# A change to a kernel

A Trainium2 kernel in Tile. Each change is traced through the code before it is run; then its result is given, and at the end why.

## The inputs

From the reference program:

~~~python
D_MODEL = 1024
BATCH = 1
SEQ = 2048
DEPTH = 2
CHUNK = 64
HEAD_DIM = 64
D_MIX = D_MODEL
A_WIDTH = D_MIX // 4
R_WIDTH = 3 * D_MIX // 8
F_WIDTH = 3 * D_MIX // 8
A_GROUPS = A_WIDTH // HEAD_DIM
R_HEADS = R_WIDTH // HEAD_DIM
F_HEADS = F_WIDTH // HEAD_DIM
A_BLOCK = 128
Q_BLOCK = 128
ROPE_THETA = 10000.0
EPS = 1e-6
A_COLS = 3 * A_WIDTH
R_COLS = 4 * R_WIDTH
F_COLS = 4 * F_WIDTH + F_HEADS
D_IN = A_COLS + R_COLS + F_COLS
kernel_name = "hybrid_gmlp_retention_fox_block"
_drawn_inputs = setup_inputs
def setup_inputs(seed: int = 0) -> dict:
    key = jax.random.key(seed)
    ks = jax.random.split(key, 9)
    f32 = jnp.float32
    x = jax.random.normal(ks[0], (BATCH, SEQ, D_MODEL), f32)
    pre_gain = 1.0 + 0.02 * jax.random.normal(ks[1], (DEPTH, D_MODEL), f32)
    post_gain = 1.0 + 0.02 * jax.random.normal(ks[2], (DEPTH, D_MODEL), f32)
    w_in = jax.random.normal(ks[3], (DEPTH, D_MODEL, D_IN), f32) * (D_MODEL ** -0.5)
    b_forget = 3.0 + 0.5 * jax.random.normal(ks[4], (DEPTH, F_HEADS), f32)
    a_norm_gain = 1.0 + 0.02 * jax.random.normal(ks[5], (DEPTH, A_GROUPS, HEAD_DIM), f32)
    a_spatial_w = jax.random.normal(ks[6], (DEPTH, A_GROUPS, A_BLOCK, A_BLOCK), f32) * (A_BLOCK ** -0.5)
    a_spatial_b = 1.0 + 0.02 * jax.random.normal(ks[7], (DEPTH, A_GROUPS, A_BLOCK), f32)
    w_out = jax.random.normal(ks[8], (DEPTH, D_MIX, D_MODEL), f32) * (D_MIX ** -0.5)
    return {"x": x, "pre_gain": pre_gain, "post_gain": post_gain, "w_in": w_in,
            "b_forget": b_forget, "a_norm_gain": a_norm_gain, "a_spatial_w": a_spatial_w,
            "a_spatial_b": a_spatial_b, "w_out": w_out}
def setup_inputs(seed=0):
    import zlib
    import numpy as np
    out = dict(_drawn_inputs(seed))
    spreads = {}
    factors = {}
    for name, (base, spread) in spreads.items():
        noise = np.random.default_rng([zlib.crc32(name.encode()), seed]).standard_normal(out[name].shape)
        drawn = base * np.exp(spread * noise) if base else spread * noise
        out[name] = __import__('jax').numpy.asarray(drawn.astype(out[name].dtype))
    for name, factor in factors.items():
        out[name] = (out[name] * factor).astype(out[name].dtype)
    return out
~~~

## The kernel

This version passes the check below. Parts that the changes do not touch are left out, as marked.

~~~python
from contextlib import ExitStack
import numpy as np
import concourse.bass as bass
import concourse.tile as tile
from concourse import mybir
from concourse._compat import with_exitstack
from concourse.masks import make_identity
F32 = mybir.dt.float32
F32R = mybir.dt.float32r
AF = mybir.ActivationFunctionType
ALU = mybir.AluOpType
AX = mybir.AxisListType
PSUM = bass.MemoryType.PSUM
DRAM = bass.MemoryType.DRAM
P = 128
SEQ = 2048
DM = 1024
NT = SEQ // P
KT = DM // P
HD = 64
NSB = 4
EPS = 1e-6
BIG = 1e30
NU = 29
LEAD = 19
PRE = 18
TLEAD = 3
ON_POOL = ((3,), (5,), (5, 8), (5, 8, 11, 14))
FW = 2
NS = 3
ORDER = 'ltesv'
EMAX = 3
QA = 4
OL = 10
OE = 18
OW = 22
OD = 3
OP = 3
OPRE = 5
class Background:
    def __init__(self):
        self.active = []
    def add(self, gen):
        try:
            next(gen)
            self.active.append(gen)
        except StopIteration:
            pass
    def tick(self):
        for gen in list(self.active):
            try:
                next(gen)
            except StopIteration:
                self.active.remove(gen)
    def drain(self):
        while self.active:
            self.tick()
def wait(n):
    for _ in range(n):
        yield
@with_exitstack
def trunk(ctx, tc, a, out):
    nc = tc.nc
    mm = nc.tensor.matmul
    depth = a["w_in"].shape[0]
    const = ctx.enter_context(tc.tile_pool(name="const", bufs=1))
    dram = ctx.enter_context(tc.tile_pool(name="dram", bufs=1, space=DRAM))
    ps = ctx.enter_context(tc.tile_pool(name="ps", bufs=1, space=PSUM))
    big = ctx.enter_context(tc.tile_pool(name="big", bufs=4))
    tp = ctx.enter_context(tc.tile_pool(name="tp", bufs=2))
    up = ctx.enter_context(tc.tile_pool(name="up", bufs=NU))
    ctx.enter_context(tc.manual_schedule())
    bg = Background()
    def U(name, dt=F32):
        return up.tile([P, 1024], dt, name=name, tag="u")
    BANKS = {"S": (512, NS), "B": (512, 6 - NS), "D": (512, 2)}
    def bank(name, tag):
        n, bufs = BANKS[tag]
        return ps.tile([P, n], F32, name=name, tag=tag, bufs=bufs)
    def big_tile(name, dt=F32):
        return big.tile([P, KT, 512], dt, name=name, tag="big")
    def small(name, shape, bufs=4):
        return tp.tile(shape, F32, name=name, tag=name, bufs=bufs)
    def heads(ap):
        return ap.rearrange("p (h d) -> p h d", d=HD)
    ident = const.tile([P, P], F32, name="ident")
    make_identity(nc, ident)
    causal = const.tile([P, 512], F32, name="causal")
    nc.gpsimd.memset(causal, 0.0)
    nc.gpsimd.affine_select(out=causal[:, 384:512], in_=causal[:, 384:512], pattern=[[-1, P]], compare_op=ALU.is_ge,
                            fill=BIG, base=0, channel_multiplier=1)
    mhalf = const.tile([P, 2], F32, name="mhalf")
    nc.vector.memset(mhalf, -0.5)
    def load_const(name, shape, src):
        t = const.tile(shape, F32, name=name)
        nc.sync.dma_start(out=t, in_=src)
        return t
    def bcast(src, n, tag):
        t = const.tile([P, n], F32, name=tag, tag=tag)
        nc.sync.dma_start(out=t, in_=src.partition_broadcast(P))
        return t
    def load_gain(src):
        t = U("gain")
        nc.sync.dma_start(out=t, in_=src.partition_broadcast(P))
        return t
    def load_x(src):
        x = U("x")
        nc.sync.dma_start(out=x, in_=src)
        return x
    def rstd_of(pieces, junk):
        ss = small("ss", [P, 2])
        rs = small("rs", [P, 1])
        for i, (ap, c) in enumerate(pieces):
            nc.scalar.activation(out=junk[:, c], in_=ap, func=AF.Square, accum_out=ss[:, i:i + 1])
        sm = ss[:, 0:1]
        if len(pieces) == 2:
            nc.gpsimd.tensor_tensor(out=rs, in0=ss[:, 0:1], in1=ss[:, 1:2], op=ALU.add)
            sm = rs
        nc.gpsimd.tensor_scalar(out=rs, in0=sm, scalar1=1.0 / DM, scalar2=EPS, op0=ALU.mult, op1=ALU.add)
        nc.gpsimd.tensor_tensor(out=rs, in0=rs, in1=mhalf[:, 0:1], op=ALU.pow)
        return rs
    def norm(x, gain, hT, t, lag, tag):
        h = U("h")
        rs = rstd_of([(x, slice(0, DM))], h)
        nc.vector.scalar_tensor_tensor(out=h, in0=x, scalar=rs, in1=gain, op0=ALU.mult, op1=ALU.mult)
        yield from wait(lag)
        for g in range(2):
            pt = bank("pt", tag)
            for k in range(4):
                kk = 4 * g + k
                nc.tensor.transpose(pt[:, k * P:(k + 1) * P], h[:, kk * P:(kk + 1) * P], ident)
            nc.scalar.copy(out=hT[t // 4][:, 4 * g:4 * g + 4, (t % 4) * P:(t % 4 + 1) * P],
                           in_=pt.rearrange("p (k c) -> p k c", c=P))
            if g == 0:
                yield
    def split(src, on_pool=False):
        t = U("HL", F32R)
        n = 1
        for d in src.shape[1:]:
            n *= d
        H, L = t[:, 0:n], t[:, 512:512 + n]
        v = (lambda ap: ap) if len(src.shape) == 2 else (lambda ap: ap.rearrange("p (k c) -> p k c", c=src.shape[2]))
        nc.scalar.copy(out=v(H), in_=src)
        eng = nc.gpsimd if on_pool else nc.vector
        eng.tensor_tensor(out=v(L), in0=src, in1=v(H), op=ALU.subtract)
        return H, L
    def weight_gen(pieces, dst, pool=lambda k: True, ahead=2):
        pend = []
        for k in range(KT + ahead):
# ... lines 150 to 165 left out
    def token_half(hT, t, g):
        return split(hT[t // 4][:, 4 * g:4 * g + 4, (t % 4) * P:(t % 4 + 1) * P])
    def token_split(hT, t):
        return [token_half(hT, t, g) for g in range(2)]
    def in_proj(l, hT, w0, cur, next_norm):
# ... lines 171 to 178 left out
        W = [w0] + [[] for _ in chunks[1:]]
        qk = [[dram.tile([2, 2 * HD + 2, SEQ], F32, name=f"qk{l}{w}{m}") for m in range(3)] for w in range(2)]
        one = U("one")
        nc.gpsimd.memset(one[0:4, :], 1.0)
        for m in range(3):
            for e in range(2):
                nc.sync.dma_start(out=qk[0][m][e, 2 * HD:].rearrange("i (b n) -> (i b) n", b=2), in_=one[0:4, :])
        vscr = dram.tile([SEQ, 6, P], F32, name=f"vscr{l}")
        gscr = [dram.tile([512, 384], F32, name=f"gscr{l}{s}") for s in range(NSB)]
        y = [dram.tile([512, DM], F32, name=f"y{l}{s}") for s in range(NSB)]
        lg = const.tile([P, 6, NT], F32, name="lg", tag="lg")
        bf = bcast(a["b_forget"][l], 6, "bf")
        qbds = tp.tile([P, 2, 2, P], F32, name="qbds", tag="qbds", bufs=1)
        nc.gpsimd.memset(qbds, 0.0)
        def qk_post(which, m, b, z):
            zt = U("zHL", F32R)
            zH, zL = zt[:, 0:512], zt[:, 512:1024]
            if which == 0:
                nc.scalar.activation(out=zH, in_=z, func=AF.Copy, scale=-0.125)
                nc.vector.scalar_tensor_tensor(out=zL, in0=z, scalar=-0.125, in1=zH, op0=ALU.mult, op1=ALU.subtract)
            else:
                nc.scalar.copy(out=zH, in_=z)
                nc.vector.tensor_tensor(out=zL, in0=z, in1=zH, op=ALU.subtract)
            for e in range(2):
                for i, zz in enumerate((zH, zL) if which else (zL, zH)):
                    nc.sync.dma_start(out=qk[which][m][e, i * HD:(i + 1) * HD, b * 512:(b + 1) * 512],
                                      in_=zz[e * HD:(e + 1) * HD, :].bitcast(F32))
        def qk_chunks(hs):
            for which in range(2):
                ci = 2 + which
                for b in range(4):
                    nxt = []
                    wg = None
                    for m in range(3):
                        z = bank("z", "D")
                        c = slice(m * P, (m + 1) * P)
                        if m == 1 and b == 3 and which == 1:
                            bg.add(a_setup())
                        if m == 0 and b == 3:
                            wg = weight_gen(chunks[ci + 1][1], W[ci + 1], lambda k: k % 3 > 0, QA)
                            for _ in range(QA):
                                next(wg)
                        for k in range(KT):
                            wH, wL = W[ci][k]
                            H, L = hs[k]
                            mm(z, lhsT=wH[:, c], rhs=H, start=(k == 0), stop=False)
                            mm(z, lhsT=wH[:, c], rhs=L, start=False, stop=False)
                            mm(z, lhsT=wL[:, c], rhs=H, start=False, stop=(k == KT - 1))
                            if m == 2 and (which, b) != (1, 3):
                                nxt.append(split(hT[(b + 1) % 4][:, k]))
                            elif m == 2 and k == 2:
                                nxt = token_split(hT, 0)
                            if wg and (m == 2 or (k % 4 == 3 and len(W[ci + 1]) < 4)):
                                next(wg, None)
                            bg.tick()
# ... lines 234 to 236 left out
        def v_post(t, z):
            vv = up.tile([P, 6, 2, HD], F32R, name="vv", tag="u")
            zv = heads(z[:, 0:384])
            nc.scalar.copy(out=vv[:, :, 0], in_=zv)
            nc.vector.tensor_tensor(out=vv[:, :, 1], in0=zv, in1=vv[:, :, 0], op=ALU.subtract)
            nc.vector.tensor_tensor(out=lg[:, :, t], in0=z[:, 384:390], in1=bf, op=ALU.add)
            nc.sync.dma_start(out=vscr[t * P:(t + 1) * P].rearrange("p h d -> p (h d)"),
                              in_=vv.rearrange("p h i d -> p (h i d)").bitcast(F32))
            if t == NT - 1:
                yield from cum_forget()
            yield
        def cum_forget():
            lgf = lg.rearrange("p h t -> p (h t)")
            e1 = tp.tile([P, 96], F32, name="e1", tag="at")
            nc.scalar.activation(out=e1, in_=lgf, func=AF.Abs)
            nc.scalar.activation(out=e1, in_=e1, func=AF.Exp, scale=-1.0)
            nc.scalar.activation(out=e1, in_=e1, func=AF.Ln, bias=1.0)
            nc.vector.scalar_tensor_tensor(out=lgf, in0=lgf, scalar=0.0, in1=e1, op0=ALU.min, op1=ALU.subtract)
            yield from wait(16)
            pt = bank("ct", "B")
            nc.tensor.transpose(pt[:96, :P], lgf, ident)
            lt = tp.tile([96, P], F32, name="lt", tag="at")
            nc.scalar.copy(out=lt, in_=pt[:96, :P])
            cs = tp.tile([96, P], F32, name="cs", tag="kT")
            nc.vector.tensor_tensor_scan(out=cs, data0=lt, data1=lt, initial=0.0, op0=ALU.add, op1=ALU.bypass)
            yield from wait(4)
            pt = bank("ct2", "B")
            mm(pt[:96, 0:1], lhsT=tri, rhs=cs[:, P - 1:P])
            off = small("off", [96, 1], bufs=1)
            nc.scalar.copy(out=off, in_=pt[:96, 0:1])
            nc.vector.tensor_scalar(out=cs, in0=cs, scalar1=off, scalar2=None, op0=ALU.add)
            cH = tp.tile([96, P], F32R, name="cH", tag="at")
            cL = tp.tile([96, P], F32R, name="cL", tag="at")
            nc.scalar.copy(out=cH, in_=cs)
            nc.vector.tensor_tensor(out=cL, in0=cs, in1=cH, op=ALU.subtract)
            for h in range(6):
                for i, cc in enumerate((cH, cL)):
                    nc.sync.dma_start(out=qk[1][h // 2][h % 2, 2 * HD + i].rearrange("(t p) -> t p", p=P),
                                      in_=cc[h * NT:(h + 1) * NT, :].bitcast(F32))
        def g_post(t, z):
            th = up.tile([P, 384], F32, name="th", tag="u")
            nc.scalar.activation(out=th, in_=z[:, :384], func=AF.Tanh, scale=0.5)
            nc.vector.scalar_tensor_tensor(out=th, in0=th, scalar=1.0, in1=z[:, :384],
                                           op0=ALU.add, op1=ALU.mult)
            nc.sync.dma_start(out=gscr[t // 4][(t % 4) * P:(t % 4 + 1) * P, :], in_=th)
            yield
        state = {}
        def r_post(m, t, z):
            if t == 0:
                state["s"] = tp.tile([P, P], F32, name="sbd", tag="sbd")
                nc.gpsimd.memset(state["s"], 0.0)
            sbd = state["s"]
            zc = z[:, 0:256].rearrange("p (c d) -> p c d", d=32)
            w3 = up.tile([P, 4, 256], F32, name="w3", tag="u")
            t1, t2, rot = w3[:, 0], w3[:, 1], w3[:, 2]
            half = lambda ap, i: ap.rearrange("p (c s d) -> p c s d", s=2, d=32)[:, :, i]
            bc = lambda tab, n: tab[:, t].unsqueeze(1).to_broadcast([P, n, 32])
            nc.vector.tensor_tensor(out=t1.rearrange("p (c d) -> p c d", d=32), in0=zc, in1=bc(cos, 8), op=ALU.mult)
            nc.vector.tensor_tensor(out=t2.rearrange("p (c d) -> p c d", d=32), in0=zc, in1=bc(sin, 8), op=ALU.mult)
            nc.gpsimd.tensor_tensor(out=half(rot, 0), in0=half(t1, 0), in1=half(t2, 1), op=ALU.subtract)
            nc.gpsimd.tensor_tensor(out=half(rot, 1), in0=half(t1, 1), in1=half(t2, 0), op=ALU.add)
            v = tp.tile([P, P], F32, name="v", tag="v")
            nc.scalar.copy(out=v, in_=z[:, 256:384])
            th = tp.tile([P, P], F32, name="rth", tag="rth")
            nc.scalar.activation(out=th, in_=z[:, 384:512], func=AF.Tanh, scale=0.5)
            g = tp.tile([P, P], F32, name="rg", tag="rg")
            nc.vector.scalar_tensor_tensor(out=g, in0=th, scalar=1.0, in1=z[:, 384:512], op0=ALU.add, op1=ALU.mult)
            kd = tp.tile([P, P], F32, name="kd", tag="kd")
            nc.gpsimd.tensor_tensor(out=heads(kd), in0=heads(rot[:, 128:256]),
                                    in1=kdec[:, 2 * m:2 * m + 2].unsqueeze(2).to_broadcast([P, 2, HD]), op=ALU.mult)
            yield from wait(4)
            pt = bank("pt", "B")
            nc.tensor.transpose(pt[:, 0:P], rot[:, 0:P], ident)
            nc.tensor.transpose(pt[:, P:2 * P], rot[:, P:2 * P], ident)
            kT = tp.tile([P, P], F32, name="kT", tag="kT")
            nc.scalar.copy(out=kT, in_=pt[:, P:2 * P])
            qbd = qbds[:, t % 2]
            nc.scalar.copy(out=qbd[0:HD, 0], in_=pt[0:HD, 0:P])
            nc.scalar.copy(out=qbd[HD:P, 1], in_=pt[HD:P, 0:P])
            qd = tp.tile([P, P], F32, name="qd", tag="qd")
            nc.vector.tensor_tensor(out=qd, in0=pt[:, 0:P], in1=qdec[:, m], op=ALU.mult)
            yield from wait(2)
            sc = bank("sc", "B")
            mm(sc[:, 0:256], lhsT=kT, rhs=qbd.rearrange("p h i -> p (h i)"))
            kv = sc[:, 256:384]
            if t < NT - 1:
                mm(kv, lhsT=kd, rhs=v)
            at = tp.tile([P, 2, P], F32, name="at", tag="at")
            nc.vector.tensor_tensor(out=at, in0=sc[:, 0:256].rearrange("p (h i) -> p h i", i=P),
                                    in1=dmat[:, 2 * m:2 * m + 2], op=ALU.mult)
            o = bank("o", "S")
            mm(o[:, 0:P], lhsT=qd, rhs=sbd, start=True, stop=False)
            yield from wait(2)
            mm(o[:, 0:HD], lhsT=at[:, 0], rhs=v[:, 0:HD], start=False, stop=False)
            mm(o[:, HD:P], lhsT=at[:, 1], rhs=v[:, HD:P], start=False, stop=True)
            if t < NT - 1:
                for e in range(2):
                    r = slice(e * HD, (e + 1) * HD)
                    nc.vector.scalar_tensor_tensor(out=sbd[r, r], in0=sbd[r, r], scalar=sdec[r, m:m + 1],
                                                   in1=kv[r, r], op0=ALU.mult, op1=ALU.add)
            yield
            mv = small("mv", [P, 2, 2])
            for e in range(2):
                bs = small("bs", [P, 6])
                nc.vector.bn_stats(out=bs, in_=o[:, e * HD:(e + 1) * HD])
                nc.vector.bn_aggr(out=mv[:, e], in_=bs)
            hr = small("hr", [P, 2])
            nc.gpsimd.tensor_scalar(out=hr, in0=mv[:, :, 1], scalar1=4.0, scalar2=4.0 * EPS, op0=ALU.mult, op1=ALU.add)
            nc.gpsimd.tensor_tensor(out=hr, in0=hr, in1=mhalf, op=ALU.pow)
            yield from wait(4)
            yr = tp.tile([P, P], F32, name="yr", tag="yr")
            for e in range(2):
                c = slice(e * HD, (e + 1) * HD)
                nc.vector.tensor_scalar(out=yr[:, c], in0=o[:, c], scalar1=mv[:, e, 0:1], scalar2=hr[:, e:e + 1],
                                        op0=ALU.subtract, op1=ALU.mult)
            nc.gpsimd.tensor_tensor(out=yr, in0=yr, in1=g, op=ALU.mult)
            yield
            nc.sync.dma_start(out=y[t // 4][(t % 4) * P:(t % 4 + 1) * P, 256 + m * P:256 + (m + 1) * P], in_=yr)
        def a_setup():
            ws = U("ws")
            wsT = ws[:, 0:512].rearrange("p (g i) -> p g i", g=4)
            ag = ws[:, 512:768]
            wsl = up.tile([P, 512], F32, name="wsl", tag="u")
            nc.sync.dma_start(out=wsl.rearrange("p (g j) -> p g j", g=4), in_=a["a_spatial_w"][l].rearrange("g i j -> i g j"))
            bs2 = const.tile([P, 4], F32, name="bs2", tag="bs2")
            nc.sync.dma_start(out=bs2, in_=a["a_spatial_b"][l].rearrange("g i -> i g"))
            nc.sync.dma_start(out=ag, in_=a["a_norm_gain"][l].rearrange("g d -> (g d)").partition_broadcast(P))
            state["ag"] = ag
            state["ws"] = wsT, bs2
            yield from wait(20)
            pt = bank("pt", "B")
            for gi in range(4):
                c = slice(gi * P, (gi + 1) * P)
                nc.tensor.transpose(pt[:, c], wsl[:, c], ident)
            nc.scalar.activation(out=ws[:, 0:512], in_=pt, func=AF.Copy, scale=0.5)
            for gi in range(4):
                nc.gpsimd.memset(wsT[64:128, gi, 0:64], 0.0)
            nc.gpsimd.tensor_scalar(out=bs2, in0=bs2, scalar1=0.5, scalar2=None, op0=ALU.mult)
        def a_post(m, t, z):
            s, r = divmod(t, 4)
            if r == 0:
                state["vu"] = U("vu")
            vn, ug = (state["vu"][:, i * 512:(i + 1) * 512].rearrange("p (e r d) -> p e r d", e=2, r=4) for i in range(2))
            uv = tp.tile([P, 256], F32, name="uv", tag="at")
            nc.scalar.activation(out=uv, in_=z[:, 0:256], func=AF.Gelu_apprx_tanh)
            th = tp.tile([P, P], F32, name="rth", tag="rth")
            nc.scalar.activation(out=th, in_=z[:, 256:384], func=AF.Tanh, scale=0.5)
            g = tp.tile([P, P], F32, name="rg", tag="rg")
            nc.vector.scalar_tensor_tensor(out=g, in0=th, scalar=1.0, in1=z[:, 256:384], op0=ALU.add, op1=ALU.mult)
            nc.gpsimd.tensor_tensor(out=ug[:, :, r], in0=heads(uv[:, 0:P]), in1=heads(g), op=ALU.mult)
            mv = small("mv", [P, 2, 2])
            for e in range(2):
                bs = small("bs", [P, 6])
                nc.vector.bn_stats(out=bs, in_=uv[:, P + e * HD:P + (e + 1) * HD])
                nc.vector.bn_aggr(out=mv[:, e], in_=bs)
            hr = small("hr", [P, 2])
            nc.gpsimd.tensor_scalar(out=hr, in0=mv[:, :, 1], scalar1=EPS, scalar2=None, op0=ALU.add)
            nc.gpsimd.tensor_tensor(out=hr, in0=hr, in1=mhalf, op=ALU.pow)
            yield from wait(3)
            for e in range(2):
                nc.vector.tensor_scalar(out=vn[:, e, r], in0=uv[:, P + e * HD:P + (e + 1) * HD],
                                        scalar1=mv[:, e, 0:1], scalar2=hr[:, e:e + 1],
                                        op0=ALU.subtract, op1=ALU.mult)
            nc.gpsimd.tensor_tensor(out=vn[:, :, r], in0=vn[:, :, r], in1=heads(state["ag"][:, m * P:(m + 1) * P]), op=ALU.mult)
            if r < 3:
                return
            yield from wait(6)
            wsT, bs2 = state["ws"]
            sc = bank("sc", "B")
            for e in range(2):
                mm(sc[:, e * 256:(e + 1) * 256], lhsT=wsT[:, 2 * m + e], rhs=vn[:, e].rearrange("p r d -> p (r d)"))
            yield
            ya = up.tile([P, 512], F32, name="ya", tag="u")
            for e in range(2):
                nc.vector.scalar_tensor_tensor(
                    out=ya.rearrange("p (r e d) -> p r e d", r=4, e=2)[:, :, e],
                    in0=sc[:, e * 256:(e + 1) * 256].rearrange("p (r d) -> p r d", d=HD),
                    scalar=bs2[:, 2 * m + e:2 * m + e + 1], in1=ug[:, e], op0=ALU.add, op1=ALU.mult)
            nc.sync.dma_start(out=y[s][:, m * P:(m + 1) * P].rearrange("(r p) c -> p r c", p=P),
                              in_=ya.rearrange("p (r c) -> p r c", r=4))
        loads = FoxLoads(l, qk, vscr)
        fx = None
        for ci in (0, 1, 4, 5, 6, 7, 8):
            kind, pieces = chunks[ci]
            n = sum(w for _, w in pieces)
            wg = weight_gen(chunks[ci + 1][1], W[ci + 1]) if ci + 1 < len(chunks) else None
            last = ci == len(chunks) - 1
            if ci == 4:
                cur = qk_chunks(cur)
            for t in range(NT):
                if wg and t >= 3:
                    next(wg, None)
                nxt = []
                z = bank("z", "S" if ci == 0 and t < 2 else "D")
                if ci == 0 and next_norm:
                    next_norm(t)
                for k in range(KT):
                    H, L = cur[k // 4]
                    wH, wL = W[ci][k]
                    c = slice((k % 4) * P, (k % 4 + 1) * P)
                    mm(z[:, :n], lhsT=H[:, c], rhs=wH[:, :n], start=(k == 0), stop=False)
                    mm(z[:, :n], lhsT=H[:, c], rhs=wL[:, :n], start=False, stop=False)
                    mm(z[:, :n], lhsT=L[:, c], rhs=wH[:, :n], start=False, stop=(k == KT - 1))
                    if ci == 1 and t == NT - 1:
                        nxt.append(split(hT[0][:, k]))
                    elif k == (5 if ci == 0 and next_norm else 0) and not (last and t == NT - 1):
                        nxt = token_split(hT, (t + 1) % NT)
                    bg.tick()
                    if last and k % 4 == 3:
                        loads.issue()
                    if fx and k % 2 and fx.chunks < PRE and t >= 10:
                        fx.s_step()
                        loads.issue()
# ... lines 450 to 455 left out
                elif kind[0] == "r":
                    bg.add(r_post(kind[1], t, z))
                else:
                    bg.add(a_post(kind[1], t, z))
                if last:
# ... lines 461 to 470 left out
    class FoxLoads:
        def __init__(self, l, qk, vscr):
            self.qk, self.vscr = qk, vscr
            self.K, self.V, self.Q, self.C = {}, {}, {}, {}
            self.queue = []
        def kv(self, h):
            if h >= 6:
                return
            m, e = divmod(h, 2)
            t = big_tile("kv", F32R)
            K = t[:, 0:4].rearrange("p c n -> p (c n)")
            V = t[:, 4:8].rearrange("p c (b d) -> p (c b) d", d=P)
            for i in range(2):
                self.queue.append((K[i * HD:(i + 1) * HD], self.qk[1][m][e, 0:HD]))
            self.queue.append((V, self.vscr[:, h].rearrange("(t p) d -> p t d", p=P)))
            self.K[h], self.V[h] = K, V
        def c(self, h):
            if h >= 6:
                return
            m, e = divmod(h, 2)
            self.C[h] = []
            for b in range(2):
                c = U("kL", F32R)
                self.queue.append((c[0:HD + 2], self.qk[1][m][e, HD:2 * HD + 2, b * 1024:(b + 1) * 1024]))
                self.C[h].append(c)
        def q(self, u):
            if u >= 6 * NSB:
                return
            h, s = divmod(u, NSB)
            m, e = divmod(h, 2)
            t = U("q", F32R).rearrange("p (i n) -> p i n", i=2)
            c = slice(s * 512, (s + 1) * 512)
            self.queue.append((t[:, 0], self.qk[0][m][e, 0:2 * HD, c]))
            self.queue.append((t[0:HD + 2, 1], self.qk[0][m][e, HD:2 * HD + 2, c]))
            self.Q[u] = t[:, 0], t[:, 1]
        def issue(self, n=1):
            for _ in range(min(n, len(self.queue))):
                o, i = self.queue.pop(0)
                nc.gpsimd.dma_start(out=o, in_=i)
    class Fox:
        def __init__(self, loads, gscr, y):
            self.ld, self.gscr, self.y = loads, gscr, y
            self.S = [(h, s, r, c) for h in range(6) for s in range(NSB) for r in range(4) for c in range(s + 1)]
            self.V = [(h, s, j) for h in range(6) for s in range(NSB) for j in range(4 * s + 4)]
            self.si = 0
            self.chunks = 0
            self.cols = 0
            self.vcols = 0
            self.vi = 0
            self.ti = 0
            self.rows = {}
            self.exps = []
            self.done = set()
            self.den = {}
            self.rd = {}
            self.T = {}
            self.o2 = {}
            self.low = None
            self.high = None
        def s_step(self):
# ... lines 531 to 541 left out
            K, Q = self.ld.K[h], self.ld.Q[4 * h + s]
# ... lines 543 to 548 left out
            S = bank("S", "S")
# ... lines 550 to 579 left out
        def e_step(self):
            if self.exps and self.exps[0][1] is not None:
                row, mn, den, key = self.exps.pop(0)
                self.done.add(key)
                nc.scalar.activation(out=row, in_=row, func=AF.Exp, scale=-1.0, bias=mn, accum_out=den)
        def t_step(self):
# ... lines 586 to 593 left out
            T = bank("T", "B")
# ... lines 595 to 597 left out
            PH, PL = t[:, 0:512], t[:, 512:1024]
# ... lines 599 to 612 left out
        def p_step(self):
            if self.high:
                self.high()
            self.high = None
        def l_step(self):
            if self.high:
                self.high()
            self.high = None
            if self.low:
                self.low()
            self.low = None
        def v_step(self):
            h, s, j = self.V[self.vi]
            m, e = divmod(h, 2)
            PH, PL = self.T.pop(self.vi)
# ... lines 628 to 630 left out
            V = self.ld.V[h]
# ... lines 632 to 636 left out
        def finish(self, h, s, acc):
# ... lines 638 to 642 left out
            lo = up.tile([HD, 512], F32, name="lo", tag="u")
# ... lines 644 to 656 left out
            nc.sync.dma_start(out=g.rearrange("p (r c) -> p r c", c=P),
                              in_=self.gscr[s][:, m * P:(m + 1) * P].rearrange("(r p) c -> p r c", p=P))
            yield from wait(FW)
            nc.vector.reciprocal(out=rd, in_=rd)
            T = bank("oT", "S")
# ... lines 662 to 706 left out
    def out_weights(l, dst):
        w = a["w_out"][l].rearrange("(k p) e -> k p e", p=P)
        pend = []
        for k in range(2 * KT + 2):
            if k < 2 * KT:
                if k % 2 == 0:
                    f = U("wf")
                    nc.sync.dma_start(out=f, in_=w[k // 2])
                pend.append(f[:, (k % 2) * 512:(k % 2 + 1) * 512])
            if k > 1:
                dst.append(split(pend[k - 2], on_pool=k % OP > 0))
            yield
    def out_proj(l, y, W, og, x_src, x_dst, hT, next_w, ahead):
        def load_y(t):
            yt = U("y")
            nc.sync.dma_start(out=yt, in_=y[t // 4][(t % 4) * P:(t % 4 + 1) * P, :])
            return yt
        def y_T(ys, g):
            T = bank("yT", "B")
            for k in range(4):
                kk = 4 * g + k
                nc.tensor.transpose(T[:, k * P:(k + 1) * P], ys[:, kk * P:(kk + 1) * P], ident)
            return split(T)
        def o_post(t, wide):
            x = load_x(x_src(t))
            o = U("o")
            rs = rstd_of(wide, o)
            yield
            for ap, c in wide:
                nc.vector.scalar_tensor_tensor(out=o[:, c], in0=ap, scalar=rs, in1=post[:, c], op0=ALU.mult, op1=ALU.mult)
            nc.vector.tensor_tensor(out=o, in0=o, in1=x, op=ALU.add)
            nc.sync.dma_start(out=x_dst(t), in_=o)
            if hT is not None:
                yield
                yield from norm(o, pre, hT, t, OL if t < NT - 2 else OE, "B")
        def last_tile(cur):
            t = NT - 1
            x = load_x(x_src(t))
            o = U("o")
            junk = U("junk")
            ss = small("ss", [P, 2])
            rs = small("rs", [P, 1])
            cs = [slice(g * 512, (g + 1) * 512) for g in range(2)]
            for g in range(2):
                oo = bank("oo", "S")
                for k in range(KT):
                    H, L = cur[k // 4]
                    c = slice((k % 4) * P, (k % 4 + 1) * P)
                    w = W[2 * k + g]
                    for xx, i, first, last in ((H, 0, True, False), (H, 1, False, False), (L, 0, False, True)):
                        mm(oo, lhsT=xx[:, c], rhs=w[i], start=(k == 0 and first), stop=(k == KT - 1 and last))
                    bg.tick()
                nc.scalar.activation(out=junk[:, cs[g]], in_=oo, func=AF.Square, accum_out=ss[:, g:g + 1])
                nc.vector.tensor_tensor(out=o[:, cs[g]], in0=oo, in1=post[:, cs[g]], op=ALU.mult)
            nc.gpsimd.tensor_tensor(out=rs, in0=ss[:, 0:1], in1=ss[:, 1:2], op=ALU.add)
            nc.gpsimd.tensor_scalar(out=rs, in0=rs, scalar1=1.0 / DM, scalar2=EPS, op0=ALU.mult, op1=ALU.add)
            nc.gpsimd.tensor_tensor(out=rs, in0=rs, in1=mhalf[:, 0:1], op=ALU.pow)
            for c in cs:
                nc.vector.scalar_tensor_tensor(out=o[:, c], in0=o[:, c], scalar=rs, in1=x[:, c], op0=ALU.mult, op1=ALU.add)
                nc.sync.dma_start(out=x_dst(t)[:, c], in_=o[:, c])
        ys = load_y(0)
        yield
        nys = load_y(1)
        yield from wait(OPRE - 4)
        post = load_gain(a["post_gain"][l])
        pre = load_gain(a["pre_gain"][l + 1]) if hT is not None else None
        cur = []
        for g in range(2):
# ... lines 775 to 779 left out
        for t in range(NT):
            if t == NT - 1 and hT is None:
                break
            oo = [bank("oo", "SD"[t % 2]) for _ in range(2)]
            wide = [(oo[g], slice(g * 512, (g + 1) * 512)) for g in range(2)]
            nxt = []
            if t == NT - 1 and next_w:
                wg = weight_gen(*next_w, lambda k: k % 3 > 0)
                next(wg)
                next(wg)
            for k in range(KT):
                H, L = cur[k // 4]
                c = slice((k % 4) * P, (k % 4 + 1) * P)
                while len(W) < min(2 * k + 6, 2 * KT):
                    next(og)
                w = W[2 * k], W[2 * k + 1]
                for x, i, first, last in ((H, 0, True, False), (H, 1, False, False), (L, 0, False, True)):
                    for g in range(2):
                        mm(oo[g], lhsT=x[:, c], rhs=w[g][i], start=(k == 0 and first), stop=(k == KT - 1 and last))
                if t + 1 < NT and k in (3, 4):
                    nxt.append(y_T(ys, k - 3))
                    if k == 4 and t + 2 < NT:
                        ys = load_y(t + 2)
                if wg:
# ... lines 804 to 809 left out
        if hT is None:
            last_tile(cur)
    x_src = lambda t: a["x"][t * P:(t + 1) * P, :]
    hT = [big_tile(f"hT{b}") for b in range(4)]
    W0 = []
    first_w = lambda l: [(a["w_in"][l].rearrange("(k p) e -> k p e", p=P)[:, :, 3072:3456], 384),
                         (a["w_in"][l].rearrange("(k p) e -> k p e", p=P)[:, :, 3840:3846], 6)]
    xq = {}
    def next_norm(t):
        if t + 4 < NT:
            xq[t + 4] = load_x(x_src(t + 4))
        if t + 2 < NT:
            bg.add(norm(xq.pop(t + 2), pg, hT, t + 2, 10, "B"))
    wg = weight_gen(first_w(0), W0, lambda k: k % 3 > 0)
    for t in range(4):
        if t == 1:
# ... lines 826 to 830 left out
    cur = []
    for _ in norm(xq.pop(0), pg, hT, 0, 0, "B"):
        cur.append(token_half(hT, 0, 0))
    next(wg)
    cur.append(token_half(hT, 0, 1))
    next(wg)
    bg.add(norm(xq.pop(1), pg, hT, 1, 3, "B"))
    for _ in wg:
        pass
    cos = load_const("cos", [P, NT, 32], a["cos"].rearrange("(t p) d -> p t d", p=P))
    sin = load_const("sin", [P, NT, 32], a["sin"].rearrange("(t p) d -> p t d", p=P))
    dmat = load_const("dmat", [P, 6, P], a["dmat"].rearrange("h j i -> j h i"))
    qdec = load_const("qdec", [P, 3, P], a["qdec"].rearrange("m p i -> p m i"))
    kdec = load_const("kdec", [P, 6], a["kdec"])
    sdec = load_const("sdec", [P, 3], a["sdec"])
    tri = load_const("tri", [96, 96], a["tri"])
    for l in range(depth):
        fx, y = in_proj(l, hT, W0, cur, next_norm if l == 0 else None)
        W = []
        og = out_weights(l, W)
        for i in fox(fx):
            if i >= len(fx.V) - OW and i % OD:
                next(og, None)
            if l == depth - 1 and i == len(fx.V) - OPRE:
                op = out_proj(l, y, W, og, x_src, lambda t: out[t * P:(t + 1) * P, :], None, None, None)
            elif i == len(fx.V) - OPRE:
                x1 = [dram.tile([P, DM], F32, name=f"x{l}{t}") for t in range(NT)]
# ... lines 858 to 860 left out
                nw = first_w(l + 1)
                op = out_proj(l, y, W, og, x_src, lambda t, x1=x1: x1[t], hT, (nw, W0), cur)
                x_src = lambda t, x1=x1: x1[t]
            if i >= len(fx.V) - OPRE:
                next(op)
        for _ in op:
            pass
        if l == depth - 1:
            bg.drain()
def tables():
    f = np.float32
    half = 32
    inv = f(10000.0) ** (-np.arange(half, dtype=f) / f(half))
    ang = np.arange(SEQ, dtype=f)[:, None] * inv[None, :]
    lg = np.log(1.0 - np.exp2(-5.0 - np.arange(6)))
    i = np.arange(P)
    allowed = (i[:, None] // 64) <= (i[None, :] // 64)
    dmat = np.exp(lg[:, None, None] * np.abs(i[:, None] - i[None, :])) * allowed * 0.125
    qd = np.exp(lg[:, None] * (i + 1.0)) * 0.125
    qdec = np.repeat(qd[:, None, :], HD, axis=1).reshape(3, P, P)
    kdec = np.exp(lg[None, :] * (P - 1.0 - i)[:, None])
    sdec = np.repeat(np.exp(lg * P).reshape(3, 2).T, HD, axis=0)
    c = np.arange(96)
    tri = (c[:, None] // NT == c[None, :] // NT) & (c[:, None] < c[None, :])
    t = dict(cos=np.cos(ang), sin=np.sin(ang), dmat=dmat, qdec=qdec, kdec=kdec, sdec=sdec, tri=tri)
    return {k: np.ascontiguousarray(v, dtype=f) for k, v in t.items()}
def kernel(**inputs):
    import concourse.bacc as bacc
    from concourse.bass_utils import run_bass_kernel_spmd
    arrays = {k: np.ascontiguousarray(v) for k, v in inputs.items()}
    b, s, d = arrays["x"].shape
    arrays["x"] = arrays["x"].reshape(s, d)
    arrays.update(tables())
    nc = bacc.Bacc("TRN2", target_bir_lowering=False, num_devices=1)
    a = {k: nc.dram_tensor(k, v.shape, mybir.dt.from_np(v.dtype), kind="ExternalInput").ap()
         for k, v in arrays.items()}
    out = nc.dram_tensor("out", (s, d), F32, kind="ExternalOutput").ap()
    with tile.TileContext(nc) as tc:
        trunk(tc, a, out)
    r = run_bass_kernel_spmd(nc, [arrays], core_ids=[0])
    return np.asarray(r.results[0]["out"]).reshape(b, s, d)
~~~

## The check

Each version is built for the chip and then run in the instruction-level simulator with its race detector on. The run must end, and the outputs must be finite and agree with the reference within bounds. A version can fail by a data race, a semaphore race, a deadlock, NaN or inf, wrong values, a read of memory that it has not written, or a refusal by the build. The simulator fills memory that was never written with NaN and refuses most reads of bytes that still belong to an earlier tile. Tile gives a tile its slot at its first write; tiles of one tag take their slots in the order in which the code first writes them, while other ready work may be reordered; a deadlock over slots is found when the kernel is built. The race detector takes semaphore waits and drains, with what follows from them, as order. Queue order serves between TensorE's matmuls and transposes, except in the row-tile case below; on another engine it does not order a compute instruction's write after an earlier compute instruction's read, whatever the distance. It also counts as data races, when nothing orders them, two engines on one PSUM bank and 32-partition quadrant, reads included; two matmuls from different row tiles of one tiling mode into one bank and quadrant; and two Pool instructions in which different Q7 cores both read or both write the same 16 partitions, the cores being counted from each operand's start partition. A wait on an engine's compute instruction covers its earlier compute instructions. Most reads of SBUF or PSUM bytes last written under another tensor's name are refused, padding included.

## Change 1, to the kernel above

~~~diff
--- before.py
+++ after.py
@@ -21,7 +21,7 @@
 NSB = 4
 EPS = 1e-6
 BIG = 1e30
-NU = 29
+NU = 28
 LEAD = 19
 PRE = 18
 TLEAD = 3
@@ -36,6 +36,7 @@
 OW = 22
 OD = 3
 OP = 3
+RW = (4, 2, 3)
 OPRE = 5
 class Background:
     def __init__(self):
@@ -71,6 +72,7 @@
     up = ctx.enter_context(tc.tile_pool(name="up", bufs=NU))
     ctx.enter_context(tc.manual_schedule())
     bg = Background()
+    BD = nc.vector.tensor_copy
     def U(name, dt=F32):
         return up.tile([P, 1024], dt, name=name, tag="u")
     BANKS = {"S": (512, NS), "B": (512, 6 - NS), "D": (512, 2)}
@@ -188,8 +190,10 @@
         y = [dram.tile([512, DM], F32, name=f"y{l}{s}") for s in range(NSB)]
         lg = const.tile([P, 6, NT], F32, name="lg", tag="lg")
         bf = bcast(a["b_forget"][l], 6, "bf")
-        qbds = tp.tile([P, 2, 2, P], F32, name="qbds", tag="qbds", bufs=1)
-        nc.gpsimd.memset(qbds, 0.0)
+        qbd = tp.tile([P, 2, 2, 2, P], F32R, name="qbd", tag="qbd", bufs=1)
+        zero = U("zero")
+        nc.gpsimd.memset(zero, 0.0)
+        nc.scalar.copy(out=qbd.rearrange("p a b c i -> p (a b c i)"), in_=zero)
         def qk_post(which, m, b, z):
             zt = U("zHL", F32R)
             zH, zL = zt[:, 0:512], zt[:, 512:1024]
@@ -257,7 +261,7 @@
             nc.tensor.transpose(pt[:96, :P], lgf, ident)
             lt = tp.tile([96, P], F32, name="lt", tag="at")
             nc.scalar.copy(out=lt, in_=pt[:96, :P])
-            cs = tp.tile([96, P], F32, name="cs", tag="kT")
+            cs = tp.tile([96, P], F32, name="cs", tag="yr")
             nc.vector.tensor_tensor_scan(out=cs, data0=lt, data1=lt, initial=0.0, op0=ALU.add, op1=ALU.bypass)
             yield from wait(4)
             pt = bank("ct2", "B")
@@ -281,6 +285,11 @@
             nc.sync.dma_start(out=gscr[t // 4][(t % 4) * P:(t % 4 + 1) * P, :], in_=th)
             yield
         state = {}
+        def state_parts(sbd):
+            sHL = tp.tile([P, 2, P], F32R, name="sHL", tag="sHL")
+            nc.scalar.copy(out=sHL[:, 0], in_=sbd)
+            nc.gpsimd.tensor_tensor(out=sHL[:, 1], in0=sbd, in1=sHL[:, 0], op=ALU.subtract)
+            state["sHL"] = sHL
         def r_post(m, t, z):
             if t == 0:
                 state["s"] = tp.tile([P, P], F32, name="sbd", tag="sbd")
@@ -289,51 +298,69 @@
             zc = z[:, 0:256].rearrange("p (c d) -> p c d", d=32)
             w3 = up.tile([P, 4, 256], F32, name="w3", tag="u")
             t1, t2, rot = w3[:, 0], w3[:, 1], w3[:, 2]
+            kvHL = tp.tile([P, 2, 256], F32R, name="kvHL", tag="kvHL")
+            kHL, vHL = kvHL[:, 0], kvHL[:, 1]
             half = lambda ap, i: ap.rearrange("p (c s d) -> p c s d", s=2, d=32)[:, :, i]
             bc = lambda tab, n: tab[:, t].unsqueeze(1).to_broadcast([P, n, 32])
             nc.vector.tensor_tensor(out=t1.rearrange("p (c d) -> p c d", d=32), in0=zc, in1=bc(cos, 8), op=ALU.mult)
             nc.vector.tensor_tensor(out=t2.rearrange("p (c d) -> p c d", d=32), in0=zc, in1=bc(sin, 8), op=ALU.mult)
             nc.gpsimd.tensor_tensor(out=half(rot, 0), in0=half(t1, 0), in1=half(t2, 1), op=ALU.subtract)
             nc.gpsimd.tensor_tensor(out=half(rot, 1), in0=half(t1, 1), in1=half(t2, 0), op=ALU.add)
-            v = tp.tile([P, P], F32, name="v", tag="v")
-            nc.scalar.copy(out=v, in_=z[:, 256:384])
+            k = rot[:, P:2 * P]
+            nc.gpsimd.tensor_tensor(out=heads(k), in0=heads(k),
+                                    in1=kdec[:, 2 * m:2 * m + 2].unsqueeze(2).to_broadcast([P, 2, HD]), op=ALU.mult)
+            nc.scalar.copy(out=vHL[:, 0:P], in_=z[:, 256:384])
+            nc.vector.tensor_tensor(out=vHL[:, P:2 * P], in0=z[:, 256:384], in1=vHL[:, 0:P], op=ALU.subtract)
             th = tp.tile([P, P], F32, name="rth", tag="rth")
             nc.scalar.activation(out=th, in_=z[:, 384:512], func=AF.Tanh, scale=0.5)
             g = tp.tile([P, P], F32, name="rg", tag="rg")
             nc.vector.scalar_tensor_tensor(out=g, in0=th, scalar=1.0, in1=z[:, 384:512], op0=ALU.add, op1=ALU.mult)
-            kd = tp.tile([P, P], F32, name="kd", tag="kd")
-            nc.gpsimd.tensor_tensor(out=heads(kd), in0=heads(rot[:, 128:256]),
-                                    in1=kdec[:, 2 * m:2 * m + 2].unsqueeze(2).to_broadcast([P, 2, HD]), op=ALU.mult)
-            yield from wait(4)
+            yield from wait(RW[0])
             pt = bank("pt", "B")
             nc.tensor.transpose(pt[:, 0:P], rot[:, 0:P], ident)
-            nc.tensor.transpose(pt[:, P:2 * P], rot[:, P:2 * P], ident)
-            kT = tp.tile([P, P], F32, name="kT", tag="kT")
-            nc.scalar.copy(out=kT, in_=pt[:, P:2 * P])
-            qbd = qbds[:, t % 2]
-            nc.scalar.copy(out=qbd[0:HD, 0], in_=pt[0:HD, 0:P])
-            nc.scalar.copy(out=qbd[HD:P, 1], in_=pt[HD:P, 0:P])
-            qd = tp.tile([P, P], F32, name="qd", tag="qd")
-            nc.vector.tensor_tensor(out=qd, in0=pt[:, 0:P], in1=qdec[:, m], op=ALU.mult)
-            yield from wait(2)
+            nc.tensor.transpose(pt[:, P:2 * P], k, ident)
+            w4 = U("w4", F32R)
+            qkH, qkL, atH, atL = (w4[:, i * 256:(i + 1) * 256] for i in range(4))
+            nc.scalar.copy(out=qkH, in_=pt[:, 0:256])
+            nc.vector.tensor_tensor(out=qkL, in0=pt[:, 0:256], in1=qkH, op=ALU.subtract)
+            bd = qbd[:, t % 2]
+            for e in range(2):
+                r = slice(e * HD, (e + 1) * HD)
+                BD(out=bd[r, :, e], in_=w4[r, 0:512].rearrange("p (x y i) -> p x y i", x=2, y=2)[:, :, 0])
+            if t < NT - 1:
+                nc.scalar.copy(out=kHL[:, 0:P], in_=k)
+                nc.gpsimd.tensor_tensor(out=kHL[:, P:2 * P], in0=k, in1=kHL[:, 0:P], op=ALU.subtract)
+            yield from wait(RW[1])
             sc = bank("sc", "B")
-            mm(sc[:, 0:256], lhsT=kT, rhs=qbd.rearrange("p h i -> p (h i)"))
+            three = lambda H, L: ((H[0], H[1]), (H[0], L[1]), (L[0], H[1]))
+            for i, (x, w) in enumerate(three((qkH[:, P:2 * P], bd[:, 0]), (qkL[:, P:2 * P], bd[:, 1]))):
+                mm(sc[:, 0:256], lhsT=x, rhs=w.rearrange("p h i -> p (h i)"), start=(i == 0), stop=(i == 2))
+            at = tp.tile([P, 256], F32, name="at", tag="at")
+            nc.vector.tensor_tensor(out=at.rearrange("p (h i) -> p h i", i=P), in0=sc[:, 0:256].rearrange("p (h i) -> p h i", i=P),
+                                    in1=dmat[:, 2 * m:2 * m + 2], op=ALU.mult)
+            nc.scalar.copy(out=atH, in_=at)
+            nc.gpsimd.tensor_tensor(out=atL, in0=at, in1=atH, op=ALU.subtract)
             kv = sc[:, 256:384]
             if t < NT - 1:
-                mm(kv, lhsT=kd, rhs=v)
-            at = tp.tile([P, 2, P], F32, name="at", tag="at")
-            nc.vector.tensor_tensor(out=at, in0=sc[:, 0:256].rearrange("p (h i) -> p h i", i=P),
-                                    in1=dmat[:, 2 * m:2 * m + 2], op=ALU.mult)
+                for i, (x, w) in enumerate(three((kHL[:, 0:P], vHL[:, 0:P]), (kHL[:, P:2 * P], vHL[:, P:2 * P]))):
+                    mm(kv, lhsT=x, rhs=w, start=(i == 0), stop=(i == 2))
             o = bank("o", "S")
-            mm(o[:, 0:P], lhsT=qd, rhs=sbd, start=True, stop=False)
-            yield from wait(2)
-            mm(o[:, 0:HD], lhsT=at[:, 0], rhs=v[:, 0:HD], start=False, stop=False)
-            mm(o[:, HD:P], lhsT=at[:, 1], rhs=v[:, HD:P], start=False, stop=True)
+            if t > 0:
+                sHL = state["sHL"]
+                for i, (x, w) in enumerate(three((qkH[:, 0:P], sHL[:, 0]), (qkL[:, 0:P], sHL[:, 1]))):
+                    mm(o[:, 0:P], lhsT=x, rhs=w, start=(i == 0), stop=False)
             if t < NT - 1:
                 for e in range(2):
                     r = slice(e * HD, (e + 1) * HD)
                     nc.vector.scalar_tensor_tensor(out=sbd[r, r], in0=sbd[r, r], scalar=sdec[r, m:m + 1],
                                                    in1=kv[r, r], op0=ALU.mult, op1=ALU.add)
+                state_parts(sbd)
+            yield from wait(RW[2])
+            for e in range(2):
+                c = slice(e * P, (e + 1) * P)
+                v = lambda i: vHL[:, i * P + e * HD:i * P + (e + 1) * HD]
+                for i, (x, w) in enumerate(three((atH[:, c], v(0)), (atL[:, c], v(1)))):
+                    mm(o[:, e * HD:(e + 1) * HD], lhsT=x, rhs=w, start=(t == 0 and i == 0), stop=(i == 2 and (e == 1 or t == 0)))
             yield
             mv = small("mv", [P, 2, 2])
             for e in range(2):
@@ -341,7 +368,8 @@
                 nc.vector.bn_stats(out=bs, in_=o[:, e * HD:(e + 1) * HD])
                 nc.vector.bn_aggr(out=mv[:, e], in_=bs)
             hr = small("hr", [P, 2])
-            nc.gpsimd.tensor_scalar(out=hr, in0=mv[:, :, 1], scalar1=4.0, scalar2=4.0 * EPS, op0=ALU.mult, op1=ALU.add)
+            nc.gpsimd.tensor_scalar(out=hr, in0=mv[:, :, 1], scalar1=4.0, scalar2=0.0, op0=ALU.mult, op1=ALU.add)
+            nc.gpsimd.tensor_tensor(out=hr, in0=hr, in1=reps[:, 2 * m:2 * m + 2], op=ALU.add)
             nc.gpsimd.tensor_tensor(out=hr, in0=hr, in1=mhalf, op=ALU.pow)
             yield from wait(4)
             yr = tp.tile([P, P], F32, name="yr", tag="yr")
@@ -840,7 +868,7 @@
     cos = load_const("cos", [P, NT, 32], a["cos"].rearrange("(t p) d -> p t d", p=P))
     sin = load_const("sin", [P, NT, 32], a["sin"].rearrange("(t p) d -> p t d", p=P))
     dmat = load_const("dmat", [P, 6, P], a["dmat"].rearrange("h j i -> j h i"))
-    qdec = load_const("qdec", [P, 3, P], a["qdec"].rearrange("m p i -> p m i"))
+    reps = load_const("reps", [P, 6], a["reps"])
     kdec = load_const("kdec", [P, 6], a["kdec"])
     sdec = load_const("sdec", [P, 3], a["sdec"])
     tri = load_const("tri", [96, 96], a["tri"])
@@ -875,14 +903,13 @@
     lg = np.log(1.0 - np.exp2(-5.0 - np.arange(6)))
     i = np.arange(P)
     allowed = (i[:, None] // 64) <= (i[None, :] // 64)
-    dmat = np.exp(lg[:, None, None] * np.abs(i[:, None] - i[None, :])) * allowed * 0.125
-    qd = np.exp(lg[:, None] * (i + 1.0)) * 0.125
-    qdec = np.repeat(qd[:, None, :], HD, axis=1).reshape(3, P, P)
+    dmat = np.exp(lg[:, None, None] * (np.abs(i[:, None] - i[None, :]) - (i[None, :] + 1.0) - (P - 1.0 - i[:, None]))) * allowed
+    reps = 4.0 * EPS * (8.0 * np.exp(-lg[None, :] * (i[:, None] + 1.0))) ** 2
     kdec = np.exp(lg[None, :] * (P - 1.0 - i)[:, None])
     sdec = np.repeat(np.exp(lg * P).reshape(3, 2).T, HD, axis=0)
     c = np.arange(96)
     tri = (c[:, None] // NT == c[None, :] // NT) & (c[:, None] < c[None, :])
-    t = dict(cos=np.cos(ang), sin=np.sin(ang), dmat=dmat, qdec=qdec, kdec=kdec, sdec=sdec, tri=tri)
+    t = dict(cos=np.cos(ang), sin=np.sin(ang), dmat=dmat, reps=reps, kdec=kdec, sdec=sdec, tri=tri)
     return {k: np.ascontiguousarray(v, dtype=f) for k, v in t.items()}
 def kernel(**inputs):
     import concourse.bacc as bacc
~~~

### Trace

1. The hunks in order.
   - `NU = 28` (was 29) shrinks pool `up`, tag `u`, by one 4 KiB slot; `RW` holds wait counts; `BD` names `nc.vector.tensor_copy`.
   - `qbds` [P,2,2,P] F32 becomes `qbd` [P,2,2,2,P] F32R, filled by a ScalarE copy of a new `u` tile, `zero`.
   - `cs` moves from tag `kT` to tag `yr`.
   - `state_parts` adds `sHL` [P,2,P] F32R, two slots.
   - `r_post` gains `kvHL` and `w4`, loses `v`, `kd`, `kT`, `qd`, and its three products become triples of float32r matmuls.
   - `hr` takes its epsilon from `reps`; the table `qdec` gives way to `reps`, and `dmat` changes.

2. Space. Added per partition: `qbd` 4096 - 2048 = 2048 bytes; `kvHL` 2 x 2048 = 4096; `sHL` 2 x 1024 = 2048. Removed: four [P,P] tags with two slots each, 4096; `qdec` 1536 against 24 for `reps`. That is about +2.5 KiB, against the 4096 bytes given back by `NU`. The total falls, so the allocation closes.

3. Is `zero` complete and legal? `nc.gpsimd.memset(zero, 0.0)` writes 1024 floats, and the copy moves 2·2·2·128 = 1024 elements into all of `qbd`. The float32r bytes come from a rounding ScalarE write. Pool touches SBUF only. The block-diagonal zeros therefore exist before any `BD`.

4. Shapes of `BD`. Input `w4[r, 0:512]` seen as (x,y,i) with `[:, :, 0]` gives [64,2,128]: qH at columns 0:128 and qL at 256:384. The output `bd[r, :, e]` is [64,2,128]. Both start at partition 64e. For e=0 the written rows are 0-63 at head slot 0; for e=1, rows 64-127 at slot 1. The opposite halves are never written after the zeroing, at t=0, t=1 or t=15. The slice `t % 2` is reused at t+2, after the reads of t; these are accesses to one tile, so Tile tracks them.

5. The scores. `three` yields (H,H), (H,L), (L,H); with `qkH[:, P:2 * P]` as the transposed k and `bd[:, 0]`, `bd[:, 1]` as q parts, this gives [j, (h,i)]. `start=(i == 0)` clears the bank once. `kv` then opens its own group at columns 256:384 and clears the bits again; does that spoil the scores? Their three matmuls are finished, and the Trainium skill's PSUM page says `first_mm` clears bits and not data. VectorE reads the scores between the two groups in the code; Tile orders accesses to one bank by different engines.

6. The bank `o`. For t=0 no state is read: e=0 starts at i=0, sums three matmuls into columns 0:64, then e=1 starts, clearing bits only after e=0 is complete. For t=8, `mm(o[:, 0:P], ..., start=(i == 0), stop=False)` sets bits on columns 0:128, and the six later matmuls run with start False and add. For t=15 the state is used and `kv` is skipped. No group loses a partial sum, since another tile's `o` is another bank.

7. Is `state["sHL"]` there for t=1? `bg.add` runs the first piece; after `wait(4)` and `wait(2)`, six ticks later, t=0 writes `sbd` and calls `state_parts`. Tile t=1 begins eight ticks later and reads at its own sixth tick. The same offset holds through t=15, which reads the parts of t=14. At the next m, t=0 makes a new `sbd` and skips the read, so no old state enters. In each tile the matmuls on the old `sHL` are coded before the new one. `sbd` is wholly zeroed by memset, so its off-diagonal blocks are finite. Two slots suffice.

8. `kvHL` lifetime. First written at tick 0, last read at tick 4+2+3 = 9. The next tile takes the second slot at tick 8, and the one after at tick 16. Two slots cover it, with the release coded seven ticks earlier. At t=15 the k half stays unwritten, but both the k split and the `kv` matmuls stand under `t < NT - 1`, so nothing reads it.

9. Bank pressure. `o` is taken at tick 6 and last read near 6+3+1+4 = 14; the next tile takes another at 14. Tag S has 3 banks. `pt` is read out within its piece; `sc` is used within one piece too. The two ScalarE and VectorE readers of `pt` share a bank, which Tile serializes.

10. The algebra. k is multiplied by `kdec` in place, γ^(127-j), on Pool before its transpose; the state product uses the same k, as `kd` did. New `dmat` carries γ^(|i-j|-(i+1)-(127-j)), so the 127-j factors cancel and scores hold γ^(|i-j|-(i+1)). The state term has q without decay. Thus o is scaled by 8·γ^-(i+1) per row and head. The group normalization cancels the factor if epsilon scales by its square: `reps = 4.0 * EPS * (8.0 * np.exp(-lg*(i+1)))**2`, [128,6], indexed by partition = token, which is the row of `o`. Largest factor: ln γ = -0.0317, γ^-128 ≈ 58, so 8·γ^-128 ≈ 466, harmless. Values agree.

11. `hr`: mult by 4.0, add 0.0, then `reps[:, 2*m:2*m+2]` and `pow`; shapes [P,2] throughout, SBUF only, on Pool. All Pool operands in the new lines start at partition 0, so the cores split them alike.

12. Names. `qdec`, `kT`, `v`, `kd` and `qd` have no remaining printed use; `a["reps"]` is in the table dictionary. `cs` in tag `yr` is [96,128], inside the [P,P] slot; its last reads lie in `cum_forget`, in the v chunk, before r tiles.

13. Slots of tag `u`: does 28 suffice? In an r chunk: current and next weights up to 16, tokens 4, pending weight loads about 2 or 3, then `w3` (ticks 0-4) and `w4` (ticks 4-9), which overlap a following `w3`: about 3. That is near 26. In the qk chunks there are 8 `hs`, 8 weights, 4 next weights, the pending weight loads, `ws` and `wsl`, `zHL`, with `hs` released as `nxt` is made. The bodies of `weight_gen` and the fox steps are partly left out, so the exact peak cannot be formed. At the in_proj entry `zero` is short-lived, and the output weights' readers are already coded.

14. Weighing: data flow, flags, order and algebra close. The riskiest new access is the read of `sHL` across generators, closed by the eight-tick spacing and the guard `if t > 0`. The remaining exposure is a slot cycle in `u` with 28 slots, which no printed line establishes. The forecast is a pass.

Verdict before the run: it passes the check (chance of passing: 77 in 100).

### Result

The version passed the check.

## Why change 1 passed

A near version was refused by the build:

~~~text
AssertionError: memset: ap has dtype dt.float32r, which MEMSET cannot write (the compiler back end fails NEFF generation with NCC_IXCG864, an ISA check); memset a float32 bitcast of the access pattern instead, ap.bitcast(dt.float32), which fills it with the constant's float32 bits (a float32r matmul truncates the low 12 mantissa bits of whatever the tile holds)
  line 922, in kernel: trunk(tc, a, out)
  line 872, in trunk: fx, y = in_proj(l, hT, W0, cur, next_norm if l == 0 else None)
  line 194, in in_proj: nc.gpsimd.memset(qbd, 0.0)
~~~

From that version to this one:

~~~diff
--- before.py
+++ after.py
@@ -22,5 +22,5 @@
 EPS = 1e-6
 BIG = 1e30
-NU = 29
+NU = 28
 LEAD = 19
 PRE = 18
@@ -192,5 +192,7 @@
         bf = bcast(a["b_forget"][l], 6, "bf")
         qbd = tp.tile([P, 2, 2, 2, P], F32R, name="qbd", tag="qbd", bufs=1)
-        nc.gpsimd.memset(qbd, 0.0)
+        zero = U("zero")
+        nc.gpsimd.memset(zero, 0.0)
+        nc.scalar.copy(out=qbd.rearrange("p a b c i -> p (a b c i)"), in_=zero)
         def qk_post(which, m, b, z):
             zt = U("zHL", F32R)
@@ -296,8 +298,7 @@
             zc = z[:, 0:256].rearrange("p (c d) -> p c d", d=32)
             w3 = up.tile([P, 4, 256], F32, name="w3", tag="u")
-            w4 = U("w4", F32R)
             t1, t2, rot = w3[:, 0], w3[:, 1], w3[:, 2]
-            kHL, at, vHL = (w3[:, i].bitcast(F32R) if i != 1 else w3[:, i] for i in (0, 1, 3))
-            qkH, qkL, atH, atL = (w4[:, i * 256:(i + 1) * 256] for i in range(4))
+            kvHL = tp.tile([P, 2, 256], F32R, name="kvHL", tag="kvHL")
+            kHL, vHL = kvHL[:, 0], kvHL[:, 1]
             half = lambda ap, i: ap.rearrange("p (c s d) -> p c s d", s=2, d=32)[:, :, i]
             bc = lambda tab, n: tab[:, t].unsqueeze(1).to_broadcast([P, n, 32])
@@ -319,4 +320,6 @@
             nc.tensor.transpose(pt[:, 0:P], rot[:, 0:P], ident)
             nc.tensor.transpose(pt[:, P:2 * P], k, ident)
+            w4 = U("w4", F32R)
+            qkH, qkL, atH, atL = (w4[:, i * 256:(i + 1) * 256] for i in range(4))
             nc.scalar.copy(out=qkH, in_=pt[:, 0:256])
             nc.vector.tensor_tensor(out=qkL, in0=pt[:, 0:256], in1=qkH, op=ALU.subtract)
@@ -333,4 +336,5 @@
             for i, (x, w) in enumerate(three((qkH[:, P:2 * P], bd[:, 0]), (qkL[:, P:2 * P], bd[:, 1]))):
                 mm(sc[:, 0:256], lhsT=x, rhs=w.rearrange("p h i -> p (h i)"), start=(i == 0), stop=(i == 2))
+            at = tp.tile([P, 256], F32, name="at", tag="at")
             nc.vector.tensor_tensor(out=at.rearrange("p (h i) -> p h i", i=P), in0=sc[:, 0:256].rearrange("p (h i) -> p h i", i=P),
                                     in1=dmat[:, 2 * m:2 * m + 2], op=ALU.mult)
~~~

The easiest place to break was the zeroing of `qbd`. Each `BD` fills only rows `r` of head slot `e`; the opposite halves keep their initial bytes, and the score matmuls read them at every tile. So the initial zeros must exist, and their write must be legal for a float32r tile.

The near version wrote `nc.gpsimd.memset(qbd, 0.0)` and was refused at that line: "ap has dtype dt.float32r, which MEMSET cannot write". This version puts the memset on the F32 tile `zero` and brings the zeros over with `nc.scalar.copy(out=qbd.rearrange("p a b c i -> p (a b c i)"), in_=zero)`. Both sides hold 1024 elements per partition, so every byte of `qbd` is written by an instruction allowed to produce float32r.

The rule comes from the message. The old kernel's `nc.gpsimd.memset(qbds, 0.0)` was protected by the F32 dtype of `qbds`.

The other hunks did not cause that refusal; whether the near version would have passed with this line alone changed was not run. Two of the remaining risks close in the code: `if t > 0` skips the unset state, and in `o` and `sc` each group's `start` comes only after the preceding group in that bank is complete.

On a chip. No chip run of this version is shown, and a pass in the simulator leaves that open.

The trace in hindsight. The forecast was right. Step 3 decided it: the memset goes to `zero`, and ScalarE writes the float32r bytes, though it did not name the ban on a float32r MEMSET.

Step 1 is false in "its three products become triples": four do, namely scores, `kv`, the state term and attention times values. Step 12 lists `v` among names with "no remaining printed use"; the new `v = lambda i:` is called as `v(0)` and `v(1)`. Its "in the v chunk" is false too: `cum_forget` starts from `v_post` of the last v tile and writes and reads `cs` only after `yield from wait(16)`, sixteen ticks on, so those reads run in the following chunk, still before the r tiles. Step 13's "about 3" for `w3` and `w4` is two by code order, at ticks 4 and 8.

Step 13 otherwise leaned on estimates and left-out lines such as `weight_gen`; the pass settles that 28 slots build without a deadlock.

To carry over. When a tile that is zeroed once changes to float32r, check that the instruction zeroing it may write that dtype; here a float32 memset followed by a ScalarE copy was accepted where a direct MEMSET was refused.
